# A change to a kernel

A Trainium2 kernel in raw Bass. Each change is traced through the code before it is run; then its result is given, and at the end why.

## The inputs

From the reference program:

~~~python
D_MODEL = 2048
BATCH = 1
SEQ = 512
DEPTH = 1
DEC_BATCH = 8
DEC_SEQ = 1
PAST_LEN = 512
PAGE_SIZE = 128
ATTN_WIDTH = D_MODEL // 2
POOL_WIDTH = D_MODEL - ATTN_WIDTH
N_HEADS = 8
HEAD_DIM = ATTN_WIDTH // N_HEADS // 2
N_QK_HEADS = 2 * N_HEADS
V_DIM = 2 * HEAD_DIM
POOL_WINDOWS = (2, 4, 8, 16)
N_POOL_GROUPS = len(POOL_WINDOWS)
POOL_GROUP = POOL_WIDTH // N_POOL_GROUPS
POOL_STATE = max(POOL_WINDOWS) - 1
PROJ_WIDTH = 3 * ATTN_WIDTH + POOL_WIDTH
D_FF = -(-(8 * D_MODEL) // (3 * 256)) * 256
PLE_DIM = 256
ROPE_THETA = 10000.0
Q_BLOCK = 128
EPS = 1e-6
kernel_name = "hybrid_diffattn_multiscale_pool_decoder_step"
_drawn_inputs = setup_inputs
def setup_inputs(seed: int = 0) -> dict:
    key = jax.random.key(seed)
    ks = jax.random.split(key, 32)
    f = jnp.float32
    n_pages = PAST_LEN // PAGE_SIZE
    n_used = DEC_BATCH * n_pages
    n_pool = n_used + n_used // 4
    nrm = lambda i, shape, s: jax.random.normal(ks[i], shape, f) * s
    page_table = jax.random.permutation(ks[7], n_pool)[:n_used].reshape(DEC_BATCH, n_pages).astype(jnp.int32)
    return {
        "x_prompt": nrm(0, (BATCH, SEQ, D_MODEL), 1.0),
        "x_sample": nrm(1, (DEC_BATCH, DEC_SEQ, D_MODEL), 1.0),
        "p_prompt": nrm(2, (DEPTH, BATCH, SEQ, PLE_DIM), 1.0),
        "p_sample": nrm(3, (DEPTH, DEC_BATCH, DEC_SEQ, PLE_DIM), 1.0),
        "cache_k": nrm(4, (DEPTH, n_pool, PAGE_SIZE, N_QK_HEADS, HEAD_DIM), 1.0),
        "cache_v": nrm(5, (DEPTH, n_pool, PAGE_SIZE, N_HEADS, V_DIM), 1.0),
        "state_pool": nrm(6, (DEPTH, DEC_BATCH, POOL_STATE, POOL_WIDTH), 1.0),
        "page_table": page_table,
        "g_mix": 1.0 + nrm(8, (DEPTH, D_MODEL), 0.02),
        "w_in": nrm(9, (DEPTH, D_MODEL, PROJ_WIDTH), D_MODEL ** -0.5),
        "w_out": nrm(10, (DEPTH, D_MODEL, D_MODEL), D_MODEL ** -0.5),
        "lambda_q1": nrm(11, (DEPTH, HEAD_DIM), 0.1),
        "lambda_k1": nrm(12, (DEPTH, HEAD_DIM), 0.1),
        "lambda_q2": nrm(13, (DEPTH, HEAD_DIM), 0.1),
        "lambda_k2": nrm(14, (DEPTH, HEAD_DIM), 0.1),
        "g_sub": 1.0 + nrm(15, (DEPTH, V_DIM), 0.02),
        "w_pool": nrm(16, (DEPTH, N_POOL_GROUPS, POOL_GROUP, POOL_GROUP), POOL_GROUP ** -0.5),
        "pool_scale": 1.0 + nrm(17, (DEPTH, POOL_WIDTH), 0.02),
        "g_ffn": 1.0 + nrm(18, (DEPTH, D_MODEL), 0.02),
        "w_gate_up": nrm(19, (DEPTH, D_MODEL, 2 * D_FF), D_MODEL ** -0.5),
        "w_down": nrm(20, (DEPTH, D_FF, D_MODEL), D_FF ** -0.5),
        "g_ple": 1.0 + nrm(21, (DEPTH, D_MODEL), 0.02),
        "w_ple_gate": nrm(22, (DEPTH, D_MODEL, D_MODEL), D_MODEL ** -0.5),
        "w_ple_proj": nrm(23, (DEPTH, PLE_DIM, D_MODEL), PLE_DIM ** -0.5),
        "g_final": 1.0 + nrm(24, (D_MODEL,), 0.02),
    }
def setup_inputs(seed=0):
    import zlib
    import numpy as np
    out = dict(_drawn_inputs(seed))
    spreads = {}
    factors = {'g_mix': 2.839,
     'lambda_k2': 3.322,
     'g_sub': 6.166,
     'pool_scale': 5.886,
     'g_ffn': 4.995,
     'g_ple': 8.0,
     'g_final': 2.827}
    for name, (base, spread) in spreads.items():
        noise = np.random.default_rng([zlib.crc32(name.encode()), seed]).standard_normal(out[name].shape)
        drawn = base * np.exp(spread * noise) if base else spread * noise
        out[name] = __import__('jax').numpy.asarray(drawn.astype(out[name].dtype))
    for name, factor in factors.items():
        out[name] = (out[name] * factor).astype(out[name].dtype)
    return out
~~~

## The kernel

This version passes the check below. Parts that the changes do not touch are left out, as marked.

~~~python
from contextlib import ExitStack
import numpy as np
import concourse.bass as bass
from concourse import mybir
ALU = mybir.AluOpType
ACT = mybir.ActivationFunctionType
AX = mybir.AxisListType
F32 = mybir.dt.float32
F32R = mybir.dt.float32r
I32 = mybir.dt.int32
ds = bass.ds
P = 128
D = 2048
SEQ = 512
NB = 8
T = SEQ + NB
HT = T // 2
KD = D // P
NH = 8
HD = 64
# ... lines 21 to 34 left out
SL = 16 * P
FF = DFF // P
NS = FF
HK = KD // 2
# ... lines 39 to 42 left out
BLOCKS = len(GROUPS) + 1
Y_PARTS = (((0, HK), (HK, HK)), tuple((k, HK // 2) for k in range(0, KD, HK // 2)))
FIFTH = GROUPS[0] - 1
# ... lines 46 to 52 stand in the diff
SLABS = PLE_N + KD
MIXED = PT - 2
OUT_T = 4 * NH + MIXED
# ... lines 56 to 59 left out
A11, S1, S2, A12, S3, S4, A22 = range(7)
# ... lines 61 to 74 left out
V_MIX, V_FFN, V_PLE, V_FINAL, V_POOL, V_SUB = 0, 16, 32, 48, 64, 72
V_ALL = 73
# ... lines 77 to 115 left out
def rope_tables():
    half = HD // 2
    inv = np.float32(10000.0) ** (-np.arange(half, dtype=np.float32) / np.float32(half))
# ... lines 119 to 132 left out
class Slab:
    def __init__(self, number, half=0):
        self.index = number + 2 * half
        self.slot = number % 2
        self.home = 2 if isinstance(number, int) and number == 2 else self.slot
        self.turn = number // 2 + half + (RAW_SLABS if number >= PLE_N else 0)
# ... lines 139 to 155 left out
            assert self.k == per, (self.k, per)
        self.base, self.k = outer + (end - start) * per, 0
def quarter(i):
# ... lines 159 to 165 stand in the diff
    return ap.rearrange("p (a b) -> p a b", a=2)
def layer(nc, x_prompt, x_sample, p_prompt, p_sample, cache_k, cache_v, state_pool, page_table,
          g_mix, w_in, w_out, lq1, lk1, lq2, lk2, g_sub, w_pool, pool_scale, g_ffn, w_gate_up,
# ... lines 169 to 178 left out
    w_pg_v = w_ple_gate[0].rearrange("(k p) n -> p k n", p=P)
# ... lines 180 to 183 left out
    with ExitStack() as ctx:
# ... lines 185 to 190 left out
        raw = [sb(f"raw{i}", [P, SL]) for i in range(2)]
# ... lines 192 to 195 left out
        xh = sb("x_high", [P, KD, T], F32R)
        xl = sb("x_low", [P, KD, T], F32R)
# ... lines 198 to 200 left out
        gains = sb("gains", [P, V_ALL])
# ... lines 202 to 209 left out
        with ExitStack() as mixing:
            region = sb("region", [P, KD * T], where=mixing)
            with ExitStack() as early:
                k_now = sb("k_now", [P, T], where=early)
                q_now = sb("q_now", [P, T], where=early)
                v_now = sb("v_now", [P, T], where=early)
                v_nat = sb("v_nat", [P, SEQ], where=early)
                nat = sb("nat", [P, T], where=early)
                small = sb("small", [P, 1512], where=early)
                pt_sb = sb("page_table_sb", [1, NB * NPG], I32, where=early)
            act_h = sb("act_high", [P, 4, T], F32R, where=mixing)
            act_l = sb("act_low", [P, 4, T], F32R, where=mixing)
        xt_h = sb("half_sums_high", [P, 3, HK, HT], F32R)
        xt_l = sb("half_sums_low", [P, 3, HK, HT], F32R)
# ... lines 224 to 232 left out
        h_all = late.rearrange("p (k t) -> p k t", k=KD)
# ... lines 234 to 301 left out
        t4_rows = flat[:, 4 * T:4 * T + (HK - 1) * HT].rearrange("p (k t) -> p k t", k=HK - 1)
# ... lines 303 to 310 left out
        def cells(x, a, b):
            return x[:, a * HT:b * HT]
# ... lines 313 to 321 stand in the diff
        lam_in = small[0:1, 0:4 * HD].rearrange("p (a d) -> p a d", a=4)
        lam_pr = small[0:1, 256:256 + 2 * HD].rearrange("p (a d) -> p a d", a=2)
# ... lines 324 to 339 left out
        names = """
            t_scaled t_summed t_high t_low t4_high t4_low out_read part_high part_low sum_done prod_done copied joined cell_sums cell_high cell_low h_saved added first_high first_low rest_high rest_low
            w_low_done o_high_done o_low_done onew_low setup_landed gains_landed rope_landed x_turned state_landed misc_stored
            h_spilled x_low dotted mail_ready naturals_stored
# ... lines 344 to 350 left out
            act_step w_high_done x_high lam_summed lam_exped swapped maxed multiplied v_ready
# ... lines 352 to 354 left out
        S = {n: sem(n) for n in names}
# ... lines 356 to 359 left out
        ple_landed = [sem(f"ple_slab_landed{i}") for i in range(2)]
# ... lines 361 to 368 left out
        def y_cells(b, k, w=HK):
            return h_all[:, k:k + w, b * P:(b + 1) * P]
        def y_scaled(b, k, w=HK):
            if b < 2:
                return y_cells(b, k, w)
            return raw[b - 2][:, k * P:(k + w) * P].rearrange("p (k n) -> p k n", n=P)
# ... lines 375 to 377 left out
        def _(sp):
            def load(slab, src, first=False):
                if not first:
                    sp.wait_ge(S["w_low_done"], slab.index - 1)
                k = src.shape[1]
                sp.dma_start(raw[slab.slot][:, :].rearrange("p (k n) -> p k n", k=k), src)\
# ... lines 384 to 396 left out
            first = raw[0][:, :].rearrange("p (k n) -> p k n", k=KD)
# ... lines 398 to 433 left out
            sp.wait_ge(S["x_low"], KD)
# ... lines 435 to 481 left out
            def load_pair(n, odd):
                if odd:
                    places, landed = raw_odd, odd_landed
                else:
                    places, landed = [raw[0][:, :], raw[1][:, :]], raw_landed
                for i in (0, 1):
                    sp.dma_start(places[i].rearrange("p (k n) -> p k n", k=KD), src_ffn(n, i)).then_inc(landed[i], 16)
            for i in (0, 1):
                sp.wait_ge(S["w_low_done"], FFN_N - 1 + i)
                sp.dma_start(raw[i][:, :].rearrange("p (k n) -> p k n", k=KD), src_ffn(0, i)).then_inc(raw_landed[i], 16)
            sp.wait_ge(S["t_low"], 3 * (HK - 1))
            sp.wait_ge(S["t4_low"], 2)
# ... lines 494 to 499 left out
            def load_down(n):
# ... lines 501 to 504 left out
                for i in (0, 1):
                    place, landed = (raw_odd[i], odd_landed[i]) if odd else (raw[i][:, :], raw_landed[i])
# ... lines 507 to 510 left out
            def load_operand(g, i):
                n, t0, at = FIFTH if g == 0 else GROUPS[g], FIRST[g], GROUP_AT[g]
                sp.wait_ge(S["prod_done"], 7 * (NS - 1 + (4 * g if g > 1 else 0)) + i + 1)
                for place, rows in zip(views[i], (act_hd, act_ld)):
                    sp.dma_start(place[:, at:at + n, :].bitcast(F32), rows[:, CELL[i], t0:t0 + n, :])\
                        .then_inc(op_landed[i], 16)
            def load_fifth(i):
                sp.wait_ge(op_landed[i], 32)
                for place, rows in zip(views[i], (act_hd, act_ld)):
                    sp.dma_start(place[:, FIFTH:FIFTH + 1, :].bitcast(F32), rows[:, CELL[i], FIFTH:FIFTH + 1, :])\
                        .then_inc(op_landed[i], 16)
# ... lines 522 to 530 stand in the diff
            pair_step(0, 0)
            pair_step(1, 1)
            with sp.Fori(0, NS // 2 - 2) as j:
# ... lines 534 to 536 left out
            def load_h(i):
                tiles = slice((5 * T, 8 * T, 10 * T)[i], (8 * T, 10 * T, KD * T)[i])
# ... lines 539 to 542 left out
            for n in range(NS + 1, ALL):
                g, early = divmod(n - NS - 1, 4)
                if early == 0 and g < len(GROUPS) and g != 1:
# ... lines 546 to 550 left out
                if early == 0 and g < len(GROUPS) and g != 1:
# ... lines 552 to 577 left out
            with sp.Fori(0, KD // 2 - 2) as j:
                for s in (0, 1):
                    load(Slab(PLE_N + s + 2, j), w_pg_v[:, :, ds((2 * j + s + 2) * P, P)])
                sp.wait_ge(S["wp_low"], j + 1)
                load_wp(j + 1)
            for m in (KD - 2, KD - 1):
                load(Slab(PLE_N + m), w_pg_v[:, :, m * P:(m + 1) * P])
# ... lines 585 to 597 left out
        def _(pe):
            def mm(o, l, r, start=True, stop=True):
                return pe.matmul(o, l, r, start=start, stop=stop)
            def product(pair, w_high, w_low, x_high, x_low, first, last):
                for n, (w, x) in enumerate(((w_high, x_high), (w_high, x_low), (w_low, x_high))):
# ... lines 603 to 606 left out
            def begin(slab, t, first=False):
                pe.wait_ge(S["w_low_done"], slab.index + 1)
                if not first:
                    pe.wait_ge(S["acc_free"], t - 1)
            def part_of(slab, pair, t, ks, waits=None):
                for k in ks:
                    if waits:
                        waits(k)
                    ins = product(pair, wh[slab.home][:, k * P:(k + 1) * P],
                                  wl[slab.home][:, k * P:(k + 1) * P],
                                  xh[:, k, :], xl[:, k, :], k == 0, k == KD - 1)
# ... lines 618 to 646 left out
            def x_waits(base):
                return lambda k: pe.wait_ge(S["x_low"], base + k + 1)
# ... lines 649 to 887 left out
            def out_second(m, k):
# ... lines 889 to 891 left out
                mm(acc[m][:, 1, 0:HT], w_high, xl[:, k, HT:T], start=False, stop=False)
                mm(acc[m][:, 1, 0:HT], w_low, xh[:, k, HT:T], start=False, stop=False)
            def out_both(m, k):
                slab = Slab(OUT_N + m)
                w_high, w_low = (w[slab.home][:, k * P:(k + 1) * P] for w in (wh, wl))
                for n, (w, x) in enumerate(((w_high, xh), (w_high, xl), (w_low, xh))):
# ... lines 898 to 962 left out
            for k in range(KD - 1):
                part_of(slab, acc[1], FFN_T - 1, (k,)).then_inc(S["out_read"], 1)
            part_of(slab, acc[1], FFN_T - 1, (KD - 1,))
            def half_product(s, i, bank, start=False, at_tiles=range(HK), needs=None):
# ... lines 967 to 969 left out
                x_high, x_low = views[i]
                def add(w, x, first, last):
                    return pe.matmul(bank, w, x, start=start and first, stop=last, skip_group_check=True)
                for k, tile in enumerate(at_tiles):
                    col = slice(at + k * P, at + (k + 1) * P)
                    if needs:
                        needs(i, k)
                    add(w_high[:, col], x_high[:, tile, :], k == 0, False)
                    add(w_high[:, col], x_low[:, tile, :], False, False)
                    ins = add(w_low[:, col], x_high[:, tile, :], False, k == len(at_tiles) - 1)
                ins.then_inc(S["prod_done"], 1)
            def strassen(s, par, q=range(HK), before=None, needs=None):
# ... lines 982 to 995 left out
                before(S4)
                half_product(s, S4, z, False, q, needs)
# ... lines 998 to 1000 left out
            def ffn_pair(s, par):
                if is_first(s):
                    def ready(i):
# ... lines 1004 to 1007 left out
                        elif i == A22:
                            pe.wait_ge(S["t4_low"], 3)
                    def needs(i, k):
                        if i == A11:
                            pe.wait_ge(S["x_low"], KD + k + 1)
                        elif i == S1 and k in (0, HK - 1):
                            pe.wait_ge(S["t_low"], 3 * k + 1 if k else 3 * (HK - 1))
                        elif i in (S2, S3) and k == 0:
# ... lines 1016 to 1021 stand in the diff
                        pe.wait_ge(S["acc_free"], FFN_T)
                    else:
# ... lines 1024 to 1044 left out
                    ins = pe.transpose(sc[:, 0, SC_P + k * NB:SC_P + (k + 1) * NB], ps_nat[:, k * P:(k + 1) * P], ident[0:NB, 0:NB])
                ins.then_inc(S["p_turned"], 1)
            def first_two():
# ... lines 1048 to 1054 stand in the diff
                        ins.then_inc(S["acc_ready"], 1)
                pe.wait_ge(S["added"], 6 * (ND - 1))
                pe.wait_ge(S["first_low"], EARLY_QUARTERS + 1)
# ... lines 1058 to 1148 left out
            def half_column(i, ks):
                s, a, tokens, n = quarter(i)
                for k in ks:
                    w_high, w_low = wh[s][:, k * P:(k + 1) * P], wl[s][:, k * P:(k + 1) * P]
                    for c, (w, x) in enumerate(((w_high, xh), (w_high, xl), (w_low, xh))):
# ... lines 1154 to 1201 left out
        def _(act):
            A = Steps(act, S["act_step"])
            def high(slab, n=KD):
                act.wait_ge(raw_landed[slab.slot], 16 * (slab.turn + 1))
                act.activation(wh[slab.home][:, 0:n * P], raw[slab.slot][:, 0:n * P], ACT.Copy).then_inc(S["w_high_done"], 1)
# ... lines 1207 to 1215 left out
            def x_high(k, gain):
                act.activation(xh[:, k, :], h_all[:, k, :], ACT.Copy,
                               scale=gains[:, gain + k:gain + k + 1]).then_inc(S["x_high"], 1)
            def root(phase):
                act.wait_ge(S["stats_ready"], phase)
                if phase == 2:
                    act.activation(halves(rstd[:, :]), sc_t, ACT.Sqrt, scale=1.0 / D, bias=eps).then_inc(S["root_ready"], 1)
                else:
                    for a in (0, 1):
                        ins = act.activation(rstd[:, a * HT:(a + 1) * HT], (mbank, obank)[a][:, 0:HT], ACT.Sqrt,
                                             scale=1.0 / D, bias=eps)
# ... lines 1227 to 1270 left out
            def root_x():
                act.wait_ge(S["rest_landed"], 16)
                act.wait_ge(S["x_summed"], 1)
                act.activation(x_inv[:, 0:4], x_sum[:, 0:4], ACT.Sqrt, scale=1.0 / D, bias=eps).then_inc(S["x_rooted"], 1)
# ... lines 1275 to 1298 left out
            act.activation(qb[0:NB, 0:512], sc[0:NB, 0, :], ACT.Copy).then_inc(S["q_copied"], 1)
            act.activation(qb[0:NB, 512:1024], sc[0:NB, 1, :], ACT.Copy).then_inc(S["q_copied"], 1)
# ... lines 1301 to 1311 left out
            def exps(g, b):
# ... lines 1313 to 1316 left out
                for c in (0, 1):
                    ins = act.activation(probs[:, c, 0:n], sc[:, c, 0:n], ACT.Exp, bias=top[:, c:c + 1],
                                         scale=-1.0, accum_out=esum[:, 4 * c + b:4 * c + b + 1])
# ... lines 1320 to 1342 left out
            def square_o(g):
                act.wait_ge(S["o_ready"], 4 * g + 4)
                act.wait_ge(S["e_inv_ready"], g + 1)
                for b in range(4):
                    ins = act.activation(probs[:, 0, b * P:(b + 1) * P], obank[:, b * P:(b + 1) * P], ACT.Square,
                                         scale=e_inv[:, b:b + 1], accum_out=o_ss[:, b:b + 1])
                A.step(ins)
                A.wait()
                act.activation(o_root, o_ss, ACT.Sqrt, scale=1.0 / P, bias=eps).then_inc(S["o_squared"], 1)
            def segment(g, fill):
# ... lines 1353 to 1380 left out
                take("o", g, q_all[:, g, 0:SEQ], mbank[:, :], scale=gsub)
# ... lines 1382 to 1395 left out
            def pooled_high(*ts):
                act.wait_ge(S["acc_ready"], turn(u_slab(NH - 1)) + 1)
                for t in ts:
                    act.activation(xh[:, NH + t, :], k_all[:, mixed_place(t), :], ACT.Copy).then_inc(S["pooled_high"], 1)
            def mixed_high(t, pair):
                act.wait_ge(S["mixed_ready"], t - MIXED + 1)
                act.activation(halves(xh[:, NH + t, :]), pair[:, :, 0:HT], ACT.Copy,
                               scale=gains[:, V_POOL + t:V_POOL + t + 1]).then_inc(S["pooled_high"], 1)
            def o_high(*ks):
                act.wait_ge(S["x_read"], 1)
                for k in ks:
                    act.activation(xh[:, k, 0:SEQ], q_all[:, k, 0:SEQ], ACT.Copy).then_inc(S["o_high_done"], 1)
            def last_fill(i):
# ... lines 1409 to 1422 left out
                elif i == 5:
                    act.activation(small[:, 1352:1353], eps, ACT.Sqrt, scale=1.0 / D, bias=eps)
                elif i == 6:
                    act.wait_ge(S["mail_ready"], MAIL["norm", NH - 1] + 1)
                    A.says(act.activation(v_squares[:, 64:128], mbank[:, 0:64], ACT.Sqrt, scale=1.0 / P, bias=eps),
# ... lines 1428 to 1430 left out
                    act.activation(xh[:, 0:NH, SEQ:T], q_all[:, :, SEQ:T], ACT.Copy).then_inc(S["onew_high"], 1)
# ... lines 1432 to 1436 left out
            def natural(i, dest, n):
                act.wait_ge(S["naturals"], i + 1)
                act.activation(dest[0:n, :].rearrange("p (a n) -> p a n", a=2), sc[0:n, :, :], ACT.Copy).then_inc(S["naturals_copied"], 1)
# ... lines 1440 to 1460 left out
            def t_scale(k, *which):
                if 2 <= k < HK - 1:
                    act.wait_ge(S["t_low"], 3 * (k - 1))
                for a in which:
                    tile = k + HK * a
                    act.activation(b_rows(k)[a], h_all[:, tile, :], ACT.Copy,
                                   scale=gains[:, V_FFN + tile:V_FFN + tile + 1]).then_inc(S["t_scaled"], 1)
            def t_highs(k):
                b1, b2 = b_rows(k)
                for n, (a, src) in enumerate(((1, b1[:, HT:T]), (2, b1[:, 0:HT]), (0, b2[:, HT:T]))):
                    act.wait_ge(S["t_summed"], 4 * k + (3 if n else 2))
# ... lines 1472 to 1485 stand in the diff
            for c in range(7, KD - 2):
                out_step(c)
                t_scale(FORMED[c], 0, 1)
                t_highs(FORMED[c])
            def cell_high(a, b, sums_ready):
                act.wait_ge(S["cell_sums"], sums_ready)
                act.activation(cells(act_hc, a, b), cells(act_cell, a, b), ACT.Copy).then_inc(S["cell_high"], 1)
            def part(n, i, src, q):
                at = PLACE[i] % 2 * HS
                act.activation(wh[PLACE[i] // 2][:, at:at + q * P], src[:, 0:q * P], ACT.Copy).then_inc(S["part_high"], 1)
            def copy(n, dest, src):
                act.activation(dest, src, ACT.Copy).then_inc(S["copied"], 1)
            def raws(odd):
                a, b = raw_odd if odd else (raw[0][:, :], raw[1][:, :])
                return a[:, 0:HS], a[:, HS:SL], b[:, 0:HS], b[:, HS:SL]
            def window(n, odd, landings, q=HK, after_a22=None, outputs=True, free=None, at_end=None):
# ... lines 1502 to 1527 left out
                part(n, S4, raw12, q)
# ... lines 1529 to 1543 left out
            def entry():
                raw11, raw12, raw21, raw22 = raws(0)
                g, u = g_row[1], u_row_f[1]
                k, (b1, b2) = HK - 1, b_rows(HK - 1)
                act.wait_ge(S["acc_free"], FFN_T - 1)
                square(1, tile_of(KD - 2), 0, KD - 2)
                act.wait_ge(raw_landed[0], 16 * (BASE + 1))
                part(0, A11, raw11, HK)
                t_scale(k, 0)
# ... lines 1553 to 1566 stand in the diff
                t_highs(k)
                act.wait_ge(S["t_low"], 3 * k + 2)
# ... lines 1569 to 1576 stand in the diff
                act.wait_ge(S["prod_done"], 2)
# ... lines 1578 to 1587 stand in the diff
                act.wait_ge(S["t4_low"], 3)
            def second():
                raw11, raw12, raw21, raw22 = raws(1)
# ... lines 1591 to 1612 left out
                part(1, S4, raw12, HK)
# ... lines 1614 to 1625 left out
            def squares_of(v):
                m = 2 * (v % 8)
                act.wait_ge(S["added"], 6 * (v + 1))
# ... lines 1629 to 1638 stand in the diff
            def visit(v):
                n = NS + v
                free = (S["act_product"], n - 1) if v < 2 else (S["added"], 6 * (v - 1))
# ... lines 1642 to 1644 left out
                elif v in (ND - 3, ND - 2):
                    def extra():
                        first_weights(v - ND + 3, 1)
                        x_high(X_ORDER[v - ND + 3], V_PLE)
# ... lines 1649 to 1656 left out
            for n in (2, 3):
                x_high(X_ORDER[n], V_PLE)
            first_weights(0, 0)
            first_weights(1, 0)
            for n in range(4, HK):
                x_high(X_ORDER[n], V_PLE)
# ... lines 1663 to 1667 left out
            def wp(j):
# ... lines 1669 to 1671 left out
                act.activation(act_h[:, 2, 0:512], wp_raw, ACT.Copy).then_inc(S["wp_high"], 1)
            for k in X_ORDER[HK:HK + 4]:
                x_high(k, V_PLE)
            root(2)
            for k in X_ORDER[HK + 4:]:
                x_high(k, V_PLE)
            act.wait_ge(S["p_copied"], 3)
            for k in (0, 1):
                act.activation(act_h[:, k, :], p_turn[:, k, :], ACT.Copy).then_inc(S["p_high"], 1)
            wp(0)
            def ple(j, more=True):
                for s in (0, 1):
# ... lines 1684 to 1690 left out
                    act.activation(hg_row[s], h_all[:, ds(m, 1), :].rearrange("p a t -> p (a t)"), ACT.Copy,
                                   scale=gains[:, ds(m + V_FINAL, 1)]).then_inc(S["hg_ready"], 1)
                    A.says(act.activation(sq[s], h_all[:, ds(m, 1), :].rearrange("p a t -> p (a t)"), ACT.Square),
# ... lines 1694 to 1698 left out
                    act.activation(ys_nat[:, ds(m * P, P)], obank[0:NB, 0:P], ACT.Copy)
                    act.activation(h_all[:, ds(m, 1), 0:SEQ], mbank[:, :].rearrange("p (a n) -> p a n", a=1),
                                   ACT.Copy).then_inc(S["y_taken"], 1)
            with act.Fori(0, KD // 2 - 1) as j:
                ple(j)
            def half_column(i):
                s, a, tokens, n = quarter(i)
                m, done = KD - 2 + s, KD - 2 + i + 1
                tile = h_all[:, m, tokens]
# ... lines 1708 to 1711 left out
                if i == 3:
                    act.activation(fin[:, 7:8], eps, ACT.Sqrt, scale=1.0 / D, bias=eps)
                act.wait_ge(S["pool_summed"], KD * 2 + m - 1)
                act.wait_ge(S["h_done"], done)
                if i < 3:
                    act.activation(hg_row[s][:, tokens], tile, ACT.Copy,
                                   scale=gains[:, m + V_FINAL:m + V_FINAL + 1]).then_inc(S["hg_ready"], 1)
                act.activation(sq[s][:, tokens], tile, ACT.Square).then_inc(S["squared"], 1)
                if i == 1:
                    act.activation(fin[:, 5:6], eps, ACT.Sqrt, scale=1.0 / D, bias=eps)
# ... lines 1722 to 1725 left out
                if a:
                    act.activation(ys_nat[:, m * P:(m + 1) * P], obank[0:NB, 0:P], ACT.Copy)
                act.activation(h_all[:, m, a * 2 * P:(a + 1) * 2 * P], mbank[:, a * 2 * P:(a + 1) * 2 * P],
                               ACT.Copy).then_inc(S["y_taken"], 1)
            def finish_root(a):
                act.wait_ge(S["fin_stats"], a + 1)
                for b in ((0, 1), (2, 3, 4))[a]:
                    n = NB if b == 4 else P
                    act.activation(fin[0:n, b:b + 1], fin_sums[b], ACT.Sqrt, scale=1.0 / D,
# ... lines 1735 to 1737 left out
            def finish(a):
                act.wait_ge(S["fin_inv"], 2 * a + 1)
                act.wait_ge(S["y_taken"], KD + 2 * a)
                if a:
                    act.wait_ge(S["w_low_done"], Slab(PLE_N + KD - 1).index + 1)
                for k in (0, HK):
                    A.step(act.activation(y_scaled(2 * a, k), y_cells(2 * a, k), ACT.Copy, scale=fin[:, 8 + 2 * a:9 + 2 * a]))
# ... lines 1745 to 1751 left out
        def _(dve):
            V = Steps(dve, S["dve_step"])
            tt, stt, ts = dve.tensor_tensor, dve.scalar_tensor_tensor, dve.tensor_scalar
            def low(slab, n=KD):
                dve.wait_ge(S["w_high_done"], slab.index + 1)
                tt(wl[slab.home][:, 0:n * P], raw[slab.slot][:, 0:n * P], wh[slab.home][:, 0:n * P].bitcast(F32),
                   ALU.subtract).then_inc(S["w_low_done"], 1)
            def x_low(k, src, scalar, base):
                dve.wait_ge(S["x_high"], base + k + 1)
# ... lines 1761 to 1765 left out
                ins.then_inc(S["x_low"], 1)
            def norm_split(phase, gain, base, k):
                x_low(k, h_all[:, k, :], gains[:, gain + k:gain + k + 1], base)
# ... lines 1769 to 1771 left out
            def copy_x(k):
                dve.wait_ge(S["x_turned"], k + 1)
                dve.tensor_copy(h_all[:, k, 0:SEQ], sc[:, k % 2, :]).then_inc(S["x_copied"], 1)
# ... lines 1775 to 1908 left out
            def pool_u(h):
# ... lines 1910 to 1923 left out
                stt(out=dest[:, 16:T], in0=a[:, 32:536], scalar=1.0 / win, in1=u[:, 32:536], op0=ALU.mult,
                    op1=ALU.subtract).then_inc(S["u_taken"], 1)
# ... lines 1926 to 2004 left out
            def pooled_low(*ts):
                for t in ts:
                    dve.wait_ge(S["pooled_high"], t + 1)
                    tt(xl[:, NH + t, :], k_all[:, mixed_place(t), :], xh[:, NH + t, :].bitcast(F32), ALU.subtract).then_inc(S["pooled_low"], 1)
            def mixed_low(t, pair):
                dve.wait_ge(S["pooled_high"], t + 1)
                stt(out=halves(xl[:, NH + t, :]), in0=pair[:, :, 0:HT], scalar=gains[:, V_POOL + t:V_POOL + t + 1],
                    in1=halves(xh[:, NH + t, :].bitcast(F32)), op0=ALU.mult,
                    op1=ALU.subtract).then_inc(S["pooled_low"], 1)
            def o_low(*ks):
                for k in ks:
                    dve.wait_ge(S["o_high_done"], k + 1)
                    tt(xl[:, k, 0:SEQ], q_all[:, k, 0:SEQ], xh[:, k, 0:SEQ].bitcast(F32), ALU.subtract).then_inc(S["o_low_done"], 1)
# ... lines 2018 to 2022 left out
            def take_new_scores():
# ... lines 2024 to 2028 left out
                tt(shift[:, 0:NB], min_all, min_past, ALU.subtract).then_inc(S["deltas"], 1)
                tt(shift[:, NB:2 * NB], min_all, s_new, ALU.subtract).then_inc(S["deltas"], 1)
# ... lines 2031 to 2065 left out
            def scale_new():
# ... lines 2067 to 2069 left out
                stt(out=q_all[:, :, SEQ:T], in0=o_new.rearrange("p (b h) -> p h b", b=NB), scalar=gsub,
                    in1=v_squares[:, 0:64].rearrange("p (b h) -> p h b", b=NB), op0=ALU.mult,
                    op1=ALU.mult).then_inc(S["onew_scaled"], 1)
            def last_fill(i):
# ... lines 2074 to 2091 left out
                elif i == 8:
# ... lines 2093 to 2095 left out
                    tt(xl[:, 0:NH, SEQ:T], q_all[:, :, SEQ:T], xh[:, 0:NH, SEQ:T].bitcast(F32),
                       ALU.subtract).then_inc(S["onew_low"], 1)
# ... lines 2098 to 2100 left out
            def add_h(t, pair, m):
                dve.wait_ge(S["acc_ready"], t + 1)
                tile = halves(h_all[:, ds(m, 1), :].rearrange("p a t -> p (a t)"))
# ... lines 2104 to 2109 left out
            def t_sums(k):
                b1, b2 = b_rows(k)
                b11, b12, b21, b22 = b1[:, 0:HT], b1[:, HT:T], b2[:, 0:HT], b2[:, HT:T]
                dve.wait_ge(S["t_scaled"], 2 * k + 2)
                tt(b22, b22, b12, ALU.subtract).then_inc(S["t_summed"], 1)
                dve.wait_ge(S["t_summed"], 4 * k + 1)
                tt(b12, b12, b11, ALU.subtract).then_inc(S["t_summed"], 1)
                tt(b11, b22, b11, ALU.add).then_inc(S["t_summed"], 1)
                dve.wait_ge(S["t_summed"], 4 * k + 3)
                tt(t4_rows[:, k, :] if k < HK - 1 else b21, b21, b11, ALU.subtract).then_inc(S["t_summed"], 1)
            def t_lows(k):
                b1, b2 = b_rows(k)
                for n, (a, src) in enumerate(((1, b1[:, HT:T]), (2, b1[:, 0:HT]), (0, b2[:, HT:T]))):
                    dve.wait_ge(S["t_high"], 3 * k + n + 1)
                    tt(xt_l[:, a, k, :], src, xt_h[:, a, k, :].bitcast(F32), ALU.subtract).then_inc(S["t_low"], 1)
# ... lines 2125 to 2137 stand in the diff
                out_step(c)
                if c in FORMED:
                    t_sums(FORMED[c])
# ... lines 2141 to 2145 left out
            def new_sum(t, step):
                b11, b12, b21, b22, t2, t3, t4 = (cells(act_cell, n, n + 1) for n in range(7))
                t1 = b12
                if step == 0:
                    dve.wait_ge(S["act_product"], 2 * t + 2)
                    ins = tt(t3, b22, b12, ALU.subtract)
                elif step == 1:
                    dve.wait_ge(S["cell_sums"], 4 * t + 1)
                    ins = tt(t1, b12, b11, ALU.subtract)
                elif step == 2:
                    ins = tt(t2, t3, b11, ALU.add)
                else:
                    dve.wait_ge(S["cell_sums"], 4 * t + 3)
                    ins = tt(t4, b21, t2, ALU.subtract)
                ins.then_inc(S["cell_sums"], 1)
            def cell_low(t, first):
                a, b = (0, 4) if first else (4, 7)
                dve.wait_ge(S["cell_high"], 2 * t + (1 if first else 2))
                tt(cells(act_lc, a, b), cells(act_cell, a, b), cells(act_hc, a, b).bitcast(F32),
                   ALU.subtract).then_inc(S["cell_low"], 1)
            def part(n, i, src, q):
                at, c = PLACE[i] % 2 * HS, q * P
                dve.wait_ge(S["part_high"], 7 * n + i + 1)
                tt(wl[PLACE[i] // 2][:, at:at + c], src[:, 0:c], wh[PLACE[i] // 2][:, at:at + c].bitcast(F32),
                   ALU.subtract).then_inc(S["part_low"], 1)
            def add_sum(dest, a, b, op, q):
                tt(dest[:, 0:q * P], a[:, 0:q * P], b[:, 0:q * P], op).then_inc(S["sum_done"], 1)
            def raws(odd):
                a, b = raw_odd if odd else (raw[0][:, :], raw[1][:, :])
# ... lines 2175 to 2198 left out
            def add_down(i, step, m, par):
                g, u = g_row[par], u_row_f[par]
                x, y, z = bank_x[1 - par], bank_y[1 - par], bank_z[1 - par]
                one, two = (h_all[:, ds(m + a, 1), :].rearrange("p a t -> p (a t)") for a in (0, 1))
# ... lines 2203 to 2222 left out
            def window(n, odd, landings, q=HK, outputs="ffn", m=None):
# ... lines 2224 to 2245 left out
                add_sum(raw11, raw21, raw11, ALU.subtract, q)
# ... lines 2247 to 2252 left out
                add_sum(raw21, raw22, raw11, ALU.subtract, q)
# ... lines 2254 to 2261 left out
                add_sum(raw12, raw12, raw11, ALU.subtract, q)
# ... lines 2263 to 2274 left out
                part(n, S4, raw12, q)
# ... lines 2276 to 2282 left out
            def entry():
                raw11, raw12, raw21, raw22 = raws(0)
                k, b2 = HK - 1, b_rows(HK - 1)[1]
                dve.wait_ge(raw_landed[1], 16 * (BASE + 1))
                add_sum(raw21, raw21, raw22, ALU.add, HK)
                out_step(KD - 2)
                part(0, A11, raw11, HK)
                dve.wait_ge(S["sum_done"], 1)
# ... lines 2291 to 2316 stand in the diff
                dve.wait_ge(odd_landed[1], 16)
                add_sum(raw21, raw21, raw22, ALU.add, HK)
                part(1, A11, raw11, HK)
# ... lines 2320 to 2323 left out
                add_sum(raw11, raw21, raw11, ALU.subtract, HK)
# ... lines 2325 to 2328 left out
                add_sum(raw21, raw22, raw11, ALU.subtract, HK)
# ... lines 2330 to 2336 left out
                add_sum(raw12, raw12, raw11, ALU.subtract, HK)
                part(1, S3, raw21, HK)
                join(0, 6, 1)
                part(1, S4, raw12, HK)
# ... lines 2341 to 2349 left out
                window(2 * j, 0, j + BASE + 1, m=j - 1)
                window(2 * j + 1, 1, j + 1, m=j - 1)
            def landings_of(n, odd):
# ... lines 2353 to 2359 stand in the diff
                dve.wait_ge(S["first_high"], EARLY_QUARTERS + count)
                tt(quarter_of(wl[s], True, a), quarter_of(raw[s], True, a), quarter_of(wh[s], True, a).bitcast(F32),
                   ALU.subtract).then_inc(S["first_low"], 1)
            def rest_low(s, a, count, high, signal):
                dve.wait_ge(S[high], count)
                tt(quarter_of(wl[s], False, a), quarter_of(raw[s], False, a), quarter_of(wh[s], False, a).bitcast(F32),
                   ALU.subtract).then_inc(S[signal], 1)
# ... lines 2367 to 2400 left out
            def wp_low(j):
                dve.wait_ge(S["wp_high"], j + 1)
                tt(act_l[:, 2, 0:512], wp_raw, act_h[:, 2, 0:512].bitcast(F32), ALU.subtract).then_inc(S["wp_low"], 1)
# ... lines 2404 to 2407 left out
            for k in (0, 1):
                dve.wait_ge(S["p_high"], k + 1)
                tt(act_l[:, k, :], p_turn[:, k, :], act_h[:, k, :].bitcast(F32), ALU.subtract).then_inc(S["p_low"], 1)
            wp_low(0)
            def ple(j, more=True):
                for s in (0, 1):
# ... lines 2414 to 2421 left out
                    tile = h_all[:, ds(m, 1), :].rearrange("p a t -> p (a t)")
# ... lines 2423 to 2429 left out
            def half_column(i):
# ... lines 2431 to 2438 left out
                tt(h_all[:, m, tokens], h_all[:, m, tokens], up_row[:, tokens], ALU.add).then_inc(S["h_done"], 1)
                if i == 3:
# ... lines 2441 to 2443 left out
                    ts(hg_row[s][:, tokens], h_all[:, m, tokens], gains[:, m + V_FINAL:m + V_FINAL + 1], None,
                       ALU.mult).then_inc(S["hg_ready"], 1)
            def finish(a):
# ... lines 2447 to 2452 left out
                if a:
                    dve.wait_ge(S["w_low_done"], Slab(PLE_N + KD - 1).index + 1)
# ... lines 2455 to 2521 left out
~~~

## The check

Each version is built for the chip and then run in the instruction-level simulator with its race detector on. The run must end, and the outputs must be finite and agree with the reference within bounds. A version can fail by a data race, a semaphore race, a deadlock, NaN or inf, wrong values, a read of memory that it has not written, or a refusal by the build. The simulator fills memory that was never written with NaN and refuses most reads of bytes that still belong to an earlier tile.

## Change 1, to the kernel above

~~~diff
--- before.py
+++ after.py
@@ -46,7 +46,7 @@
 SECOND_TURN = 8
 ND = 4 * BLOCKS
 ALL = NS + ND
-X_ORDER = (8, 9, 10, 11, 0, 1, 2, 3, 12, 13, 14, 15, 4, 5, 6, 7)
+X_ORDER = (8, 9, 12, 13, 0, 1, 4, 5, 10, 11, 14, 15, 2, 3, 6, 7)
 OUT_N = 4 * NH
 FFN_N = OUT_N + KD
 PLE_N = FFN_N
@@ -159,7 +159,9 @@
     s, a = i % 2, i // 2
     return s, a, (slice(0, 2 * P), slice(2 * P, T))[a], (2 * P, T - 2 * P)[a]
 def place_of(k):
-    return k // 8 * 8 + (k + 4) % 8
+    j = k % 8
+    rank = j % 4 // 2 * 4 + j // 4 * 2 + j % 2
+    return k // 8 * 8 + (rank + 4) % 8
 def is_first(i):
     return isinstance(i, int) and i == 0
 def halves(ap):
@@ -313,9 +315,11 @@
         def quarter_of(x, early, a):
             at = a * HS + (HK // 2 * P if early else 0)
             return x[:, at:at + HK // 2 * P]
-        views = [(xh[:, 0:HK, 0:HT], xl[:, 0:HK, 0:HT]), (xt_h[:, 1], xt_l[:, 1]), (xt_h[:, 2], xt_l[:, 2]),
-                 (xh[:, HK:KD, 0:HT], xl[:, HK:KD, 0:HT]), (xt_h[:, 0], xt_l[:, 0]),
-                 (xh[:, HK:KD, HT:T], xl[:, HK:KD, HT:T]), (xh[:, 0:HK, HT:T], xl[:, 0:HK, HT:T])]
+        xq_h, xq_l = (x[:, :, :].rearrange("p k t -> p (k t)").rearrange("p (q k t) -> p q k t", q=4, k=HK) for x in (xh, xl))
+        B11, T4, B21, B22 = range(4)
+        views = [(xq_h[:, B11], xq_l[:, B11]), (xt_h[:, 1], xt_l[:, 1]), (xt_h[:, 2], xt_l[:, 2]),
+                 (xq_h[:, B21], xq_l[:, B21]), (xt_h[:, 0], xt_l[:, 0]),
+                 (xq_h[:, B22], xq_l[:, B22]), (xq_h[:, T4], xq_l[:, T4])]
         sum_sq_ple = rstd[:, :]
         sq_ple = [halves(region[:, a * HK * HT:(a + 2) * HK * HT])[:, :, 3 * HT:4 * HT] for a in (0, 2)]
         vec_nat = k_now[0:V_ALL, 0:P]
@@ -522,9 +526,10 @@
             def load_ple(early):
                 for s in (0, 1):
                     for a in (1, 0):
-                        k = a * HK + (0 if early else HK // 2)
-                        sp.dma_start(quarter_of(raw[s], early, a).rearrange("p (k n) -> p k n", n=P),
-                                     w_pg_v[:, k:k + HK // 2, s * P:(s + 1) * P]).then_inc(ple_landed[s], 16)
+                        for c in (0, 1):
+                            k = a * HK + c * 4 + (0 if early else 2)
+                            sp.dma_start(quarter_of(raw[s], early, a)[:, c * 2 * P:(c + 1) * 2 * P].rearrange("p (k n) -> p k n", n=P),
+                                         w_pg_v[:, k:k + 2, s * P:(s + 1) * P]).then_inc(ple_landed[s], 16)
             def load_wp(j):
                 sp.dma_start(wp_raw.rearrange("p (k n) -> p k n", k=2), w_pp_v[:, :, ds(j * 2 * P, 2 * P)])\
                     .then_inc(S["wp_landed"], 16)
@@ -1016,6 +1021,8 @@
                             pe.wait_ge(S["t_low"], 3 * (HK - 1) + (2 if i == S2 else 3))
                         elif i == A12:
                             pe.wait_ge(S["x_low"], KD + HK + k + 1)
+                        elif i == S4:
+                            pe.wait_ge(S["x_low"], KD + 2 * HK + k + 1)
                     strassen(s, par, before=ready, needs=needs)
                 else:
                     if isinstance(s, int) and s == 1:
@@ -1048,7 +1055,7 @@
                 def tile(s, n):
                     k = X_ORDER[n]
                     if s == 0:
-                        pe.wait_ge(S["x_low"], 2 * KD + n + 1)
+                        pe.wait_ge(S["x_low"], 2 * KD + HK + n + 1)
                     col = slice(place_of(k) * P, (place_of(k) + 1) * P)
                     ins = product(acc[s], wh[s][:, col], wl[s][:, col], xh[:, k, :], xl[:, k, :], n == 0, n == KD - 1)
                     if n == KD - 1:
@@ -1472,14 +1479,12 @@
                     act.activation(xt_h[:, a, k, :], src, ACT.Copy).then_inc(S["t_high"], 1)
             def t4_high(dest, src):
                 act.activation(dest, src, ACT.Copy).then_inc(S["t4_high"], 1)
-            def x_high_half(k):
-                act.wait_ge(S["out_read"], k + 1)
-                act.activation(xh[:, k, 0:HT], h_all[:, k, 0:HT], ACT.Copy,
-                               scale=gains[:, V_FFN + k:V_FFN + k + 1]).then_inc(S["x_high"], 1)
-            def x_high_row(k):
-                if k < KD - 1:
-                    act.wait_ge(S["out_read"], k + 1)
-                x_high(k, V_FFN)
+            def x_high_part(q, j):
+                tile, half = j + (0 if q == B11 else HK), slice(HT, T) if q == B22 else slice(0, HT)
+                if q != B22:
+                    act.wait_ge(S["out_read"], 4 * q + j // 2 + 1)
+                act.activation(xq_h[:, q, j, :], h_all[:, tile, half], ACT.Copy,
+                               scale=gains[:, V_FFN + tile:V_FFN + tile + 1]).then_inc(S["x_high"], 1)
             out_step(5)
             out_step(6)
             act.wait_ge(S["naturals_stored"], 16 * 4)
@@ -1553,14 +1558,16 @@
                 act.wait_ge(S["sum_done"], 1)
                 part(0, S1, raw21, HK)
                 for i in range(HK):
-                    x_high_half(i)
+                    x_high_part(B11, i)
                 act.wait_ge(S["sum_done"], 2)
                 part(0, S2, raw11, HK)
                 act.wait_ge(S["t_summed"], 4 * k)
-                t4_high(xh[:, 0:4, HT:T], t4_rows[:, 0:4, :])
-                t4_high(xh[:, 4:7, HT:T], t4_rows[:, 4:7, :])
-                for i in range(HK, HK + 4):
-                    x_high_row(i)
+                act.wait_ge(S["out_read"], 6)
+                t4_high(xq_h[:, T4, 0:4, :], t4_rows[:, 0:4, :])
+                act.wait_ge(S["out_read"], 8)
+                t4_high(xq_h[:, T4, 4:7, :], t4_rows[:, 4:7, :])
+                for i in range(4):
+                    x_high_part(B21, i)
                 act.wait_ge(S["acc_free"], FFN_T)
                 t_scale(k, 1)
                 square(1, KD - 1, 1, KD - 1)
@@ -1569,8 +1576,8 @@
                 act.wait_ge(S["prod_done"], 1)
                 copy(0, g[:, 0:HT], bank_x[0])
                 part(0, A12, raw12, HK)
-                for i in range(HK + 4, KD):
-                    x_high_row(i)
+                for i in range(4, HK):
+                    x_high_part(B21, i)
                 act.wait_ge(S["sum_done"], 3)
                 part(0, S3, raw21, HK)
                 act.wait_ge(S["pool_summed"], KD)
@@ -1578,10 +1585,14 @@
                 copy(0, u[:, HT:T], bank_z[0])
                 act.wait_ge(S["prod_done"], 3)
                 copy(0, g[:, HT:T], bank_x[0])
-                act.wait_ge(S["t_summed"], 4 * HK)
-                t4_high(xh[:, k, HT:T], b2[:, 0:HT])
+                for i in range(4):
+                    x_high_part(B22, i)
                 act.wait_ge(S["sum_done"], 4)
                 part(0, S4, raw12, HK)
+                for i in range(4, HK):
+                    x_high_part(B22, i)
+                act.wait_ge(S["t_summed"], 4 * HK)
+                t4_high(xq_h[:, T4, k, :], b2[:, 0:HT])
                 part(0, A22, raw22, HK)
                 act.wait_ge(S["prod_done"], 5)
                 copy(0, u[:, 0:HT], bank_x[0])
@@ -1629,10 +1640,10 @@
                 for a in (0, 1):
                     square(2, m + a, a, 2 * (v - ND + 8) + a)
             def first_weights(s, a):
-                act.wait_ge(ple_landed[s], 32)
+                act.wait_ge(ple_landed[s], 64)
                 act.activation(quarter_of(wh[s], True, a), quarter_of(raw[s], True, a), ACT.Copy).then_inc(S["first_high"], 1)
             def rest_weights(s, a, signal):
-                act.wait_ge(ple_landed[s], 64)
+                act.wait_ge(ple_landed[s], 128)
                 act.activation(quarter_of(wh[s], False, a), quarter_of(raw[s], False, a), ACT.Copy).then_inc(S[signal], 1)
             def landings_of(n, odd):
                 return (0 if odd else BASE) + NS // 2 + 2 * ((n - NS) // 2 + 1)
@@ -2125,13 +2136,12 @@
             def t4_low(n, dest, src, high):
                 dve.wait_ge(S["t4_high"], n + 1)
                 tt(dest, src, high.bitcast(F32), ALU.subtract).then_inc(S["t4_low"], 1)
-            def x_low_half(k):
-                dve.wait_ge(S["x_high"], KD + k + 1)
-                stt(out=xl[:, k, 0:HT], in0=h_all[:, k, 0:HT], scalar=gains[:, V_FFN + k:V_FFN + k + 1],
-                    in1=xh[:, k, 0:HT].bitcast(F32), op0=ALU.mult, op1=ALU.subtract).then_inc(S["x_low"], 1)
-            def x_low_rows(*ks):
-                for k in ks:
-                    norm_split(1, V_FFN, KD, k)
+            def x_low_part(q, *js):
+                for j in js:
+                    tile, half = j + (0 if q == B11 else HK), slice(HT, T) if q == B22 else slice(0, HT)
+                    dve.wait_ge(S["x_high"], KD + HK * (B11, B21, B22).index(q) + j + 1)
+                    stt(out=xq_l[:, q, j, :], in0=h_all[:, tile, half], scalar=gains[:, V_FFN + tile:V_FFN + tile + 1],
+                        in1=xq_h[:, q, j, :].bitcast(F32), op0=ALU.mult, op1=ALU.subtract).then_inc(S["x_low"], 1)
             for c in range(KD - 2):
                 if c == HK:
                     dve.wait_ge(h_loaded[1], 16)
@@ -2291,26 +2301,27 @@
                 dve.wait_ge(S["part_low"], 1)
                 add_sum(raw11, raw21, raw11, ALU.subtract, HK)
                 part(0, S1, raw21, HK)
-                for i in range(HK):
-                    x_low_half(i)
+                x_low_part(B11, *range(HK))
                 part(0, S2, raw11, HK)
-                t4_low(0, xl[:, 0:4, HT:T], t4_rows[:, 0:4, :], xh[:, 0:4, HT:T])
+                t4_low(0, xq_l[:, T4, 0:4, :], t4_rows[:, 0:4, :], xq_h[:, T4, 0:4, :])
                 out_step(KD - 1)
-                t4_low(1, xl[:, 4:7, HT:T], t4_rows[:, 4:7, :], xh[:, 4:7, HT:T])
-                x_low_rows(HK)
+                t4_low(1, xq_l[:, T4, 4:7, :], t4_rows[:, 4:7, :], xq_h[:, T4, 4:7, :])
+                x_low_part(B21, 0)
                 t_sums(k)
                 t_lows(k)
                 dve.wait_ge(S["sum_done"], 2)
                 dve.wait_ge(S["part_low"], 2)
                 add_sum(raw21, raw22, raw11, ALU.subtract, HK)
-                x_low_rows(HK + 1)
+                x_low_part(B21, 1, 2, 3)
                 part(0, A12, raw12, HK)
-                x_low_rows(*range(HK + 2, KD))
+                x_low_part(B21, *range(4, HK))
                 part(0, S3, raw21, HK)
                 dve.wait_ge(S["part_low"], 4)
                 add_sum(raw12, raw12, raw11, ALU.subtract, HK)
-                t4_low(2, xl[:, k, HT:T], b2[:, 0:HT], xh[:, k, HT:T])
+                x_low_part(B22, *range(4))
                 part(0, S4, raw12, HK)
+                x_low_part(B22, *range(4, HK))
+                t4_low(2, xq_l[:, T4, k, :], b2[:, 0:HT], xq_h[:, T4, k, :])
                 part(0, A22, raw22, HK)
             def second():
                 raw11, raw12, raw21, raw22 = raws(1)
@@ -2353,7 +2364,7 @@
                 return (0 if odd else BASE) + NS // 2 + 2 * ((n - NS) // 2 + 1)
             def ple_row(n):
                 k = X_ORDER[n]
-                dve.wait_ge(S["x_high"], 2 * KD + n + 1)
+                dve.wait_ge(S["x_high"], 2 * KD + HK + n + 1)
                 stt(out=xl[:, k, :], in0=h_all[:, k, :], scalar=gains[:, V_PLE + k:V_PLE + k + 1],
                     in1=xh[:, k, :].bitcast(F32), op0=ALU.mult, op1=ALU.subtract).then_inc(S["x_low"], 1)
             def first_low(s, a, count):
~~~

### Trace

1. The hunks in order.
- `X_ORDER` and `place_of`: the PLE tile order and the weight column order.
- `views`: A11, A12, S4 and A22 move to contiguous quarters of `xh`/`xl`.
- SP `load_ple`: four DMAs per slab and phase, where there were two.
- PE: a new S4 wait on `x_low`, and the PLE base becomes `2*KD+HK`.
- ACT: `x_high_part`, the order inside `entry`, and thresholds 64 and 128.
- DVE: `x_low_part`, the order inside `entry`, and the base in `ple_row`.

2. Geometry. `xh` holds 16*520 = 8320 words per partition. Split by q=4, k=8, each row has 260 = HT words. Quarter q spans 2080 words, which is tiles 4q..4q+3, and row j lies in tile 4q+j//2, half j%2. The quarters are B11 in tiles 0-3, T4 in 4-7, B21 in 8-11, B22 in 12-15. They are disjoint and fill the buffer. Each view stays `[P, 8, 260]`, so `x_high[:, tile, :]` and the operand DMAs keep legal shapes. The view positions still give A12 = B21, S4 = B22 and A22 = T4, the same mathematical operands as before.

3. Does a new write land on a tile that the last output column still reads? PE does `part_of(...).then_inc(S["out_read"], 1)` on the third matmul of tile k. Matmuls complete in program order, as the Trainium skill's TensorE page states, so `out_read >= k+1` covers all reads of tile k. B11 row 0 waits for 1 (tile 0), and row 7 waits for 4 (tile 3). T4 rows 0-3 wait for 6 (tiles 4 and 5), rows 4-6 for 8 (tiles 6 and 7). B21 row 0 waits for 9, and row 7 for 12. B22 has no such wait, and tile 15 has no increment. ACT has passed `act.wait_ge(S["acc_free"], FFN_T)` before it, the same fact that let the removed `x_high_row(15)` skip its wait. Closed by that line.

4. Counts. Before `entry`, `x_high` and `x_low` stand at KD = 16. B11 brings 24, B21 32, B22 40. `(B11, B21, B22).index(q)` gives 0, 1, 2, so DVE waits for 17..24, 25..32, 33..40, in ACT's issue order. PE waits 17+k for A11, 25+k for A12, 33+k for S4. The PLE base `2*KD+HK` = 40 gives 41 for n=0 and 56 for n=15. The arithmetic agrees.

5. T4 low parts. ACT raises `t4_high` three times. Row 7 is now last, after `t_summed >= 4*HK`. DVE's `t4_low(2, ...)` reads `xq_h[:, T4, k, :]` after `t4_high >= 3`, and ACT itself waits for `t4_low` 3 at the end of `entry`. PE waits for 3 before A22. T4 row 7 is tile 7's second half, already free by `out_read >= 8`. No byte of T4 is read before its writer.

6. Deadlock in `entry`? ACT's B22 rows 0-3 follow `prod_done >= 3`. That needs products A11, S1, S2, whose lows DVE emits before `x_low_part(B22, ...)`. DVE's fourth `add_sum` precedes its B22 wait, so ACT's `sum_done >= 4` does not depend on it. ACT then does `part(S4)`, rows 4-7, t4 row 7, `part(A22)`, and DVE follows in the same order. ACT's `prod_done >= 5` needs A12 and S3, whose parts both engines passed. No cycle is found.

7. PLE weights. The early load with a=1 puts tiles 8,9 at columns 12,13 and tiles 12,13 at 14,15. `place_of(8)` = 12, `place_of(9)` = 13, `place_of(12)`: j=4, rank 2, 14, and `place_of(13)` = 15. The rest load puts 10,11 at 8,9 and 14,15 at 10,11. `place_of(10)`: rank 4, 8, and `place_of(14)`: rank 6, 10. For a=0, tiles 0,1,4,5 sit at 4..7. Every column matches. Each phase makes four DMAs of 16 per slab, 64 and then 128, as ACT now waits. The line that delays the second phase is left out, but the full-count form is unchanged.

8. PLE writes against the last down products. Each visit's views use rows, and a full tile now covers two rows of one quarter. The first eight entries, 8,9,12,13,0,1,4,5, have k%4 of 0 or 1, which is rows 0-3. The old first eight also covered rows 0-3. Entries 8..11 cover B21 and B22 rows 4-7, and the last four cover B11 and T4. That is the same product set per stage as before, so a wait on `prod_done` between stages keeps its meaning.

9. Is `h_all` final when ACT reads it? `m = 2*(v % 8)` gives two tiles per visit. DFF = 5632 gives 44 tiles, 22 per half. If group 0 has five tiles and adjacent groups share eight rows, six groups are needed, seven blocks, ND = 28. `GROUPS` itself is not printed, so this is an inference. Then tiles 8-15 are final by visit 23, tiles 0-3 by 24 and 25, tiles 4,5 by visit 26, tiles 6,7 by 27. The old entries 4..7 read tiles 0-3, covered by visit 27's `free`, `added >= 6*(v-1)` = 156. The new entries 6 and 7 read tiles 4 and 5, needing `added >= 162`. `squares_of(ND-2)` waits for that, but its place is in lines left out, as is the body of the last window. The printed lines neither close nor prove this.

10. DVE's `ple_row` waits for ACT's high part, so where ACT's read is ordered after the adds, DVE's read of the same tiles is too. PE waits for `added >= 6*(ND-1)`, which is 162. Only ACT's read in step 9 stays open.

11. Remaining waits. A guard in an unseen line that counts `x_low` to `2*KD` would now come eight early. None is printed: the printed SP guard on `x_low` waits only for `KD`, and others use `t_low` and `t4_low`. No certain fault appears on the printed lines. The riskiest new access is ACT's read of `h_all` tiles 4 and 5, a possible data race; for the rewritten storage, `act.wait_ge(S["out_read"], 4 * q + j // 2 + 1)` closes the overwrites. The forecast is a pass, with a data race as the main alternative.

Verdict before the run: it passes the check (chance of passing: 60 in 100).

### Result

The version failed with a data race.

~~~text
RaceCondition: Single-core race (core 0)
WRITE(w_high1) without proper synchronization with prior op READ(w_high1) which is PE instruction #5238, but this WRITE is only synchronized with PE instructions through #5234.
Prior Instruction I-6699 :  PE Matmult out=[dt.float32@acc1_set+512:[[1024, 128], [1, 260]]] in=[dt.float32r@x_low_set+2340:[[8320, 128], [1, 260]], dt.float32r@w_high1_set+512:[[2048, 128], [1, 128]]] start_tensor_calc=False stop_tensor_calc=False tile_size=(128, 128) tile_position=(0, 0) 
Current Instruction I-12693 : ACT Activation wait:S[sum_done]>=2 out=[dt.float32r@w_high1_set:[[2048, 128], [1, 1024]]] in=[dt.float32@raw0_set:[[2048, 128], [1, 1024]], 0, 1, 0] func=ActivationFunctionType.Copy  update:S[part_high]++1
~~~

## Trying a fix

ACT's write is `part(0, S2, raw11, HK)`, guarded by `sum_done >= 2`: 1024 words of `w_high1`, columns of tiles 0 to 7. PE's earlier read is the last output column's weights at +512, tile 4, with `x_low_set+2340`, tile 4's second half. The removed `x_high_half(7)` made ACT wait for `out_read >= 8` first. `x_high_part(B11, 7)` waits only for 4*0 + 7//2 + 1 = 4, so tiles 4 to 7 are unprotected. Change 1 set this off by packing B11 into tiles 0 to 3; its wait for 8 comes after the write. A repair must wait for 8 before S2's part, leaving B11 early. The other order lost the same way is trace step 9's: `x_high` at n = 6 reads tiles that the printed `added` waits do not cover, so it gets a guard too.

~~~diff
--- before.py
+++ after.py
@@ -1561,4 +1561,5 @@
                     x_high_part(B11, i)
                 act.wait_ge(S["sum_done"], 2)
+                act.wait_ge(S["out_read"], 8)
                 part(0, S2, raw11, HK)
                 act.wait_ge(S["t_summed"], 4 * k)
@@ -1671,4 +1672,6 @@
             first_weights(1, 0)
             for n in range(4, HK):
+                if n == 6:
+                    act.wait_ge(S["added"], 6 * (ND - 1))
                 x_high(X_ORDER[n], V_PLE)
             squares_of(ND - 1)
~~~

With `out_read >= 8`, all reads of weight columns 0 to 7 precede S2's high write, and the low write follows through `part_high`. PE raises that count without S2, and the old order waited for 8 there too, so no deadlock is expected. The `added` guard is safe if DVE finishes visit ND-2 before its row 6, which likely holds though those lines are left out. A fault hidden by the early stop, such as a stale count in unseen lines, is the main risk. Chance of passing: 77 in 100.

The patched version passed the check.

The run confirms the S2 guard: `out_read` >= 8 now precedes the write, which cures the reported race; the later waits for 6 and 8 become redundant. The patched version was not run on a chip. The `added` guard is a guess at left-out lines, and no run tested it alone. If the left-out lines already order that read, the guard adds nothing; if they do not, it supplies the missing order. The cause's "the printed `added` waits do not cover" is too strong: `squares_of` prints `act.wait_ge(S["added"], 6 * (v + 1))`, enough at v = ND-2; only its call is left out. Nor was that order "lost the same way": no wait went, `X_ORDER` moved tiles 4 and 5 forward.

## Why change 1 failed

The count that let ACT overwrite an x tile also released that tile's weight columns, because one product reads both. Before the change the waits of `x_high_half`, up to 8, protected all eight columns ahead of S2; after it, the last `out_read` wait ahead of S2's write is for 4. The rule is the checker's, and the Trainium skill's architecture page agrees: engines run in parallel, and unsynchronised access to the same memory is a real hazard. On a chip, PE could load S2's weights for the output projection (not run).

The trace in hindsight. Step 3 went wrong. It asked only whether a new write lands on an x tile still being read, and closed with `4 * q + j // 2 + 1`. It never asked what else the removed `act.wait_ge(S["out_read"], k + 1)` protected. `part_of` reads `wh[slab.home][:, k * P:(k + 1) * P]` beside `xh[:, k, :]`, so the same count frees weight column k. Setting 4 beside the old 8 at the next weight write would have shown the gap. `PLACE` is left out, so it is the message that shows S2's part to lie in the first half of `w_high1`.

Step 6 walked this stretch for deadlock only, and step 11 named the inadequate wait as the closing line. Step 11 also called the read of tiles 4 and 5 the riskiest access, and step 10 held it to be the only open one; S2's weight write was open as well. Step 3's "third matmul" also looks wrong: the message's numbering fits six matmuls per tile, two halves for each of three terms.

Step 9's doubt over ACT reading tiles 4 and 5 is not what the run reported. The patched version guards that read, so its pass does not tell whether the left-out lines already ordered it.

To carry over. When a change lowers, moves or removes a semaphore wait, list every later access that relied on the old count, on that engine or on one ordered behind it, weight buffers included, and recompute what the remaining waits cover at each.
